# A change to a kernel

A Trainium2 kernel in Tile. Each change is traced through the code before it is run; then its result is given, and at the end why.

## The inputs

From the reference program:

~~~python
D_MODEL = 1024
BATCH = 1
SEQ = 1024
DEPTH = 1
DEC_BATCH = 1
DEC_SEQ = 512
PAST_LEN = 128
GRID_W = 64
N_MEM = 256
EPS = 1e-6
POOL_GROUPS = 4
POOL_GROUP_DIM = D_MODEL // 8
POOL_WIDTH = POOL_GROUPS * POOL_GROUP_DIM
POOL_WINDOWS = (2, 4, 8, 16)
N_HEADS = 8
N_KV_HEADS = 2
HEAD_DIM = 64
ATTN_WIDTH = N_HEADS * HEAD_DIM
KV_WIDTH = N_KV_HEADS * HEAD_DIM
AXIS_DIM = HEAD_DIM // 2
ROPE_THETA = 10000.0
Q_BLOCK = 128
N_X_HEADS = 4
X_HEAD_DIM = D_MODEL // 8
X_WIDTH = N_X_HEADS * X_HEAD_DIM
N_BRANCH = 3
BRANCH_WIDTH = 512
IN_WIDTHS = (POOL_WIDTH, POOL_WIDTH, ATTN_WIDTH, KV_WIDTH, KV_WIDTH, ATTN_WIDTH, X_WIDTH, X_WIDTH, N_BRANCH * D_MODEL)
IN_DIM = 2 * POOL_WIDTH + 2 * ATTN_WIDTH + 2 * KV_WIDTH + 2 * X_WIDTH + N_BRANCH * D_MODEL
kernel_name = "hybrid_pool_gqa_xattn_gated_encoder"
_drawn_inputs = setup_inputs
def setup_inputs(seed: int = 0) -> dict:
    key = jax.random.key(seed)
    ks = jax.random.split(key, 20)
    f32 = jnp.float32
    nrm = lambda k, shape, s: (jax.random.normal(k, shape, f32) * s).astype(f32)
    return {
        "x_prompt": nrm(ks[0], (BATCH, SEQ, D_MODEL), 1.0),
        "x_sample": nrm(ks[1], (DEC_BATCH, DEC_SEQ, D_MODEL), 1.0),
        "mem_prompt": nrm(ks[2], (BATCH, N_MEM, D_MODEL), 1.0),
        "mem_sample": nrm(ks[3], (DEC_BATCH, N_MEM, D_MODEL), 1.0),
        "ln_pre": 1.0 + nrm(ks[4], (D_MODEL,), 0.02),
        "ln_post": 1.0 + nrm(ks[5], (D_MODEL,), 0.02),
        "ln_mem": 1.0 + nrm(ks[6], (D_MODEL,), 0.02),
        "w_in": nrm(ks[7], (D_MODEL, IN_DIM), D_MODEL ** -0.5),
        "b_merge": nrm(ks[8], (N_BRANCH, D_MODEL), 0.01),
        "q_norm": 1.0 + nrm(ks[9], (HEAD_DIM,), 0.02),
        "k_norm": 1.0 + nrm(ks[10], (HEAD_DIM,), 0.02),
        "w_pool": nrm(ks[11], (POOL_GROUPS, POOL_GROUP_DIM, POOL_GROUP_DIM), POOL_GROUP_DIM ** -0.5),
        "pool_scale": 1.0 + nrm(ks[12], (POOL_WIDTH,), 0.1),
        "w_mem_kv": nrm(ks[13], (D_MODEL, 2 * X_WIDTH), D_MODEL ** -0.5),
        "w_branch": nrm(ks[14], (N_BRANCH, BRANCH_WIDTH, D_MODEL), BRANCH_WIDTH ** -0.5),
        "w_out": nrm(ks[15], (D_MODEL, D_MODEL), D_MODEL ** -0.5),
    }
def setup_inputs(seed=0):
    import zlib
    import numpy as np
    out = dict(_drawn_inputs(seed))
    spreads = {}
    factors = {'ln_pre': 2.683,
     'ln_post': 10.634,
     'ln_mem': 8.0,
     'b_merge': 23.477,
     'q_norm': 8.0,
     'k_norm': 8.0}
    for name, (base, spread) in spreads.items():
        noise = np.random.default_rng([zlib.crc32(name.encode()), seed]).standard_normal(out[name].shape)
        drawn = base * np.exp(spread * noise) if base else spread * noise
        out[name] = __import__('jax').numpy.asarray(drawn.astype(out[name].dtype))
    for name, factor in factors.items():
        out[name] = (out[name] * factor).astype(out[name].dtype)
    return out
~~~

## The kernel

This version passes the check below.

~~~python
from contextlib import ExitStack
import numpy as np
import concourse.bass as bass
import concourse.tile as tile
from concourse import mybir
from concourse._compat import with_exitstack
from concourse.masks import make_identity
F32 = mybir.dt.float32
F32R = mybir.dt.float32r
AF = mybir.ActivationFunctionType
ALU = mybir.AluOpType
AX = mybir.AxisListType
P = 128
D = 1024
KC = D // P
BLK = 512
TT = BLK // P
NH, NG, HD = 8, 2, 64
NXH, XHD, NMEM = 4, 128, 256
WINDOWS = (2, 4, 8, 16)
EPS = 1e-6
PAD = 8
OFF = dict(pool_in=0, pool_gate=512, q=1024, k=1536, v=1664, attn_gate=1792, xq=2304, x_gate=2816, merge=3328)
TILES = {}
def _name(key):
    TILES[key] = len(TILES)
for _f in ("pool_in", "pool_gate", "attn_gate", "xq", "x_gate"):
    for _c in range(4):
        _name((_f, _c))
for _n in range(3):
    for _c in range(8):
        _name(("merge", _n, _c))
for _c in range(4):
    _name(("q", _c))
for _c in range(2):
    _name(("kv", _c))
for _n in range(3):
    for _c in range(4):
        _name(("branch", _n, _c))
for _h in range(4):
    for _c in range(2):
        _name(("out", _h, _c))
for _c in range(4):
    _name(("mk", _c))
for _c in range(4):
    _name(("mv", _c))
_name(("pool", 0))
@with_exitstack
def encoder_kernel(ctx: ExitStack, tc, wt, xs, ms, cols, rows, rope, edge, ys):
    nc = tc.nc
    v, act, pool, pe = nc.vector, nc.scalar, nc.gpsimd, nc.tensor
    const = ctx.enter_context(tc.tile_pool(name="const", bufs=1))
    sb = ctx.enter_context(tc.tile_pool(name="sb", bufs=1))
    st = ctx.enter_context(tc.tile_pool(name="st", bufs=8))
    ps = ctx.enter_context(tc.tile_pool(name="ps", bufs=1, space=bass.MemoryType.PSUM))
    count = [0]
    cost = [0.0]
    def nm(s):
        count[0] += 1
        return f"{s}_{count[0]}"
    def U(dt=F32):
        return sb.tile([P, D], dt, tag="u", bufs=NU, name=nm("u"))
    def HT():
        return sb.tile([P, BLK], F32R, tag="h", bufs=2 * KC, name=nm("h"))
    def PT(dt=F32R):
        return sb.tile([P, 2048], dt, tag="pt", bufs=NPT, name=nm("pt"))
    def HU(dt=F32):
        return sb.tile([P, BLK + 2 * PAD], dt, tag="hu", bufs=NHU, name=nm("hu"))
    def RAW():
        return sb.tile([P, D], F32, tag="raw", bufs=NRAW, name=nm("raw"))
    def A(dt=F32):
        return ps.tile([P, 1024], dt, tag="A", bufs=2, name=nm("A"))
    def B(dt=F32):
        return ps.tile([P, 512], dt, tag="B", bufs=4, name=nm("B"))
    def S(n):
        return st.tile([P, n], F32, tag=f"s{n}", name=nm("s"))
    def run(g):
        for _ in g:
            pass
    def weave(main, fill, share):
        owed = 0.0
        for _ in with_cost(main):
            owed += _ * share
            while owed > 0:
                c = cost[0]
                if next(fill, fill) is fill:
                    owed = -1e30
                    break
                owed -= cost[0] - c
        run(fill)
    def with_cost(g):
        c = cost[0]
        for _ in g:
            yield cost[0] - c
            c = cost[0]
        yield cost[0] - c
    def chain(*gs):
        for g in gs:
            yield from g
    def mm(out, l, r, **k):
        cost[0] += out.free_size() / 2.4
        pe.matmul(out, l, r, **k)
    def tr(out, x, i):
        cost[0] += 107 if i is ident else 56
        pe.transpose(out, x, i[:])
    def mm3(out, l, r, first, last):
        mm(out, l[0], r[0], start=first, stop=False)
        mm(out, l[0], r[1], start=False, stop=False)
        mm(out, l[1], r[0], start=False, stop=last)
    colt = const.tile([P, 44], F32, name="colt")
    nc.sync.dma_start(colt[:], cols)
    ident = const.tile([P, P], F32, name="ident")
    make_identity(nc, ident)
    identr = const.tile([P, P], F32R, name="identr")
    v.tensor_copy(identr[:], ident[:])
    mhalf = const.tile([P, 8], F32, name="mhalf")
    v.memset(mhalf[:], -0.5)
    halo = const.tile([P, 4, PAD], F32, name="halo")
    def late_constants():
        ropet = const.tile([P, 2, 8, HD // 2], F32, name="ropet")
        nc.sync.dma_start(ropet[:].rearrange("p s t d -> p (s t d)"), rope)
        gains = const.tile([P, 2, HD], F32, name="gains")
        nc.sync.dma_start(gains[:].rearrange("p i d -> p (i d)"), rows[0:1, D:D + 128].partition_broadcast(P))
        v.tensor_scalar_mul(gains[:, 0], gains[:, 0], HD ** -0.5)
        lnpost = const.tile([P, D], F32, name="lnpost")
        nc.sync.dma_start(lnpost[:], rows[0:1, 0:D].partition_broadcast(P))
        edget = const.tile([P, 64], F32, name="edget")
        nc.sync.dma_start(edget[:], edge)
        return ropet, gains, lnpost, edget
    def lo_of(out, x, hi):
        v.tensor_tensor(out, x, hi.bitcast(F32), op=ALU.subtract)
    def weights(*key):
        raw = RAW()
        nc.sync.dma_start(raw[:], wt[TILES[key]])
        hi = sb.tile([P, D], F32R, tag="whi", bufs=NW, name=nm("whi"))
        lo = sb.tile([P, D], F32R, tag="wlo", bufs=NW, name=nm("wlo"))
        pool.tensor_scalar(hi[:], raw[:], 1.0, 1.0, op0=ALU.mult, op1=ALU.mult)
        lo_of(lo[:], raw[:], hi[:])
        return hi, lo
    def rstd_of(ss, n, scale):
        r = S(n)
        pool.tensor_scalar(r[:], ss, scale, EPS, op0=ALU.mult, op1=ALU.add)
        pool.tensor_tensor(r[:], r[:], mhalf[:, :n], op=ALU.pow)
        return r
    def norm_rows(src, first=False):
        x, xn, ss = U() if first else RAW(), U(), S(1)
        nc.sync.dma_start(x[:], src)
        act.activation(xn[:], x[:], AF.Square, accum_out=ss[:])
        r = rstd_of(ss[:], 1, 1.0 / D)
        v.tensor_scalar_mul(xn[:], x[:], r[:])
        return xn
    def split_T(src, ntok, gcol, outs):
        for k in range(KC):
            tp = B()
            for t in range(ntok // P):
                tr(tp[:, t * P:(t + 1) * P], src[t][:, k * P:(k + 1) * P], ident)
            g = colt[:, gcol + k:gcol + k + 1]
            hi, lo = outs(k)
            act.activation(hi, tp[:, :ntok], AF.Identity, scale=g)
            v.scalar_tensor_tensor(lo, tp[:, :ntok], g, hi.bitcast(F32), op0=ALU.mult, op1=ALU.subtract)
            yield
    def h_phase(src, h, first=False):
        xn = []
        for t in range(TT):
            xn.append(norm_rows(src[t * P:(t + 1) * P, :], first))
            yield
        def outs(k):
            h.append((HT(), HT()))
            return h[k][0][:], h[k][1][:]
        yield from split_T(xn, BLK, 0, outs)
    def chunk(out, w, h, n=slice(None)):
        for k in range(KC):
            s = slice(k * P, (k + 1) * P)
            mm3(out, (w[0][:, s], w[1][:, s]), (h[k][0][:, n], h[k][1][:, n]), k == 0, k == KC - 1)
            if k % 2:
                yield
    def silu(h, field, c, out):
        b = B()
        yield from chunk(b[:], weights(field, c), h)
        act.activation(out, b[:], AF.Sigmoid)
        v.tensor_tensor(out, b[:], out, op=ALU.mult)
    def silus(h, field, outs):
        for c in range(4):
            if c % 2 == 0:
                outs.append(U())
            yield from silu(h, field, c, outs[c // 2][:, (c % 2) * BLK:(c % 2 + 1) * BLK])
    def split_pair(x):
        t = PT()
        tv = t[:].rearrange("p (c s n) -> p c s n", c=2, s=2)
        xv = x.rearrange("p (c n) -> p c n", c=2)
        act.activation(tv[:, :, 0], xv, AF.Copy)
        lo_of(tv[:, :, 1], xv, tv[:, :, 0])
        return [(tv[:, c, 0], tv[:, c, 1]) for c in range(2)]
    def rope_norm(src, nt, nh, i, t0):
        n = nt * nh
        shape, hshape = [P, nt, nh, HD], [P, nt, nh, HD // 2]
        def view(x):
            return x.rearrange("p (t h d) -> p t h d", t=nt, h=nh)
        ss = S(8)
        t = U()
        qn, t2 = view(t[:, 0:n * HD]), view(t[:, 512:512 + n * HD])
        act.activation(t2, src, AF.Square)
        v.reduce_sum(ss[:, :n].rearrange("p (t h) -> p t h", t=nt), t2, axis=AX.X)
        r = rstd_of(ss[:, :n], n, 1.0 / HD)
        v.tensor_tensor(qn, src, r[:].rearrange("p (t h) -> p t h", t=nt).unsqueeze(3).broadcast_to(shape), op=ALU.mult)
        g = gains[:, i].unsqueeze(1).unsqueeze(1).broadcast_to(shape)
        pool.tensor_tensor(qn, qn, g, op=ALU.mult)
        C, Sn = [ropet[:, x, t0:t0 + nt].unsqueeze(2).broadcast_to(hshape) for x in range(2)]
        ev, od = slice(0, 32), slice(32, 64)
        v.tensor_tensor(t2[:, :, :, ev], qn[:, :, :, od], Sn, op=ALU.mult)
        v.tensor_tensor(t2[:, :, :, od], qn[:, :, :, ev], Sn, op=ALU.mult)
        for x in (ev, od):
            pool.tensor_tensor(qn[:, :, :, x], qn[:, :, :, x], C, op=ALU.mult)
        v.tensor_tensor(qn[:, :, :, ev], qn[:, :, :, ev], t2[:, :, :, ev], op=ALU.subtract)
        v.tensor_tensor(qn[:, :, :, od], qn[:, :, :, od], t2[:, :, :, od], op=ALU.add)
        return qn
    def kv_phase(h, b, kt, vt):
        a = A()
        av = a[:].rearrange("p (t n) -> p t n", t=TT)
        for half in range(2):
            w = weights("kv", half)
            for kk in range(4):
                k = half * 4 + kk
                s = slice(kk * 256, kk * 256 + 256)
                for t in range(TT):
                    ts = slice(t * P, (t + 1) * P)
                    mm3(av[:, t], (h[k][0][:, ts], h[k][1][:, ts]), (w[0][:, s], w[1][:, s]),
                        k == 0 and t % 2 == 0, k == KC - 1 and t % 2 == 1)
                yield
        vv = vt[:, b * TT:(b + 1) * TT]
        src = av[:, :, 128:256].rearrange("p t (g d) -> p t g d", g=NG)
        act.activation(vv[:, :, :, 0], src, AF.Copy)
        lo_of(vv[:, :, :, 1], src, vv[:, :, :, 0])
        rot = rope_norm(av[:, :, 0:128].rearrange("p t (g d) -> p t g d", g=NG), TT, NG, 1, b * TT)
        ss = U(F32R), U(F32R)
        dv = [s[:].rearrange("p (t g r d) -> p t g r d", t=TT, g=NG, r=2) for s in ss]
        for i in range(2):
            act.activation(dv[0][:, :, :, i], rot, AF.Copy)
            lo_of(dv[1][:, :, :, i], rot, dv[0][:, :, :, i])
        yield
        for g in range(NG):
            for s in range(2):
                tp = B(F32R)
                for t in range(TT):
                    tr(tp[:, t * P:(t + 1) * P], dv[s][:, t, g].rearrange("p r d -> p (r d)"), identr)
                act.activation(kt[g][s][:, b * BLK:(b + 1) * BLK], tp[:], AF.Copy)
            yield
    def halo_phase(h):
        b = B()
        for c in range(4):
            yield from chunk(b[:, c * PAD:(c + 1) * PAD], weights("pool_in", c), h, slice(0, PAD))
        act.activation(halo[:].rearrange("p c n -> p (c n)"), b[:, :4 * PAD], AF.Copy)
    def pool_phase(h, b, nb, out):
        raw = RAW()
        nc.sync.dma_start(raw[:, :512], wt[TILES[("pool", 0)], :, :512])
        wp = U(F32R)
        w = wp[:].rearrange("p (s n) -> p s n", s=2)
        pool.tensor_scalar(w[:, 0], raw[:, :512], 1.0, 1.0, op0=ALU.mult, op1=ALU.mult)
        lo_of(w[:, 1], raw[:, :512], w[:, 0])
        gates, mixed = [], []
        def project(c):
            gate = gates[c // 2][:, (c % 2) * BLK:(c % 2 + 1) * BLK]
            o = B()
            s = slice(c * P, (c + 1) * P)
            mm3(o[:], (w[:, 0, s], w[:, 1, s]), mixed[c], True, True)
            v.scalar_tensor_tensor(gate, o[:], colt[:, 40 + c:41 + c], gate, op0=ALU.mult, op1=ALU.mult)
            if c % 2:
                out.extend(split_pair(gates[c // 2][:]))
        for c, win in enumerate(WINDOWS):
            ut, t = HU(), HU()
            bt = B()
            yield from chunk(bt[:], weights("pool_in", c), h)
            n = BLK + 2 * PAD
            act.activation(ut[:, PAD:PAD + BLK], bt[:], AF.Copy)
            for edge_, s in ((b == 0, slice(0, PAD)), (b == nb - 1, slice(PAD + BLK, n))):
                if edge_:
                    v.memset(ut[:, s], 0.0)
                else:
                    v.tensor_copy(ut[:, s], halo[:, c])
            if b < nb - 1:
                v.tensor_copy(halo[:, c], ut[:, BLK:BLK + PAD])
            cur, width = ut, 1
            while width < win:
                v.tensor_tensor(t[:, :n - width], cur[:, :n - width], cur[:, width:n], op=ALU.add)
                cur, n, width = t, n - width, width * 2
            lo = PAD - win // 2
            f = edget[:, c * 16:c * 16 + 16]
            left, right = win // 2, win // 2 - 1
            if b == 0:
                v.tensor_tensor(t[:, lo:lo + left], t[:, lo:lo + left], f[:, :left], op=ALU.mult)
            if b == nb - 1 and right:
                e = lo + BLK
                v.tensor_tensor(t[:, e - right:e], t[:, e - right:e], f[:, 8:8 + right], op=ALU.mult)
            mix = t[:, lo:lo + BLK]
            v.scalar_tensor_tensor(mix, mix, 1.0 / win, ut[:, PAD:PAD + BLK], op0=ALU.mult, op1=ALU.subtract)
            if c % 2 == 0:
                gates.append(U())
            yield from silu(h, "pool_gate", c, gates[c // 2][:, (c % 2) * BLK:(c % 2 + 1) * BLK])
            m = U(F32R)
            mh, ml = m[:, 0:BLK], m[:, BLK:2 * BLK]
            act.activation(mh, mix, AF.Copy)
            lo_of(ml, mix, mh)
            mixed.append((mh, ml))
            if c:
                project(c - 1)
            yield
        project(3)
    def mem_phase(src, out):
        xn = [norm_rows(src[t * P:(t + 1) * P, :]) for t in range(2)]
        mt = PT(), PT()
        m = [[t[:, k * 256:(k + 1) * 256] for t in mt] for k in range(KC)]
        yield from split_T(xn, NMEM, 8, lambda k: m[k])
        mk = [sb.tile([P, 1024], F32R, tag="mkv", bufs=4, name=nm("mk")) for _ in range(2)]
        mv = [sb.tile([P, 1024], F32R, tag="mkv", bufs=4, name=nm("mv")) for _ in range(2)]
        for c in range(0, 4, 2):
            bt = B()
            for i in range(2):
                yield from chunk(bt[:, i * 256:(i + 1) * 256], weights("mk", c + i), m)
            o = slice(c * 256, c * 256 + 512)
            act.activation(mk[0][:, o], bt[:], AF.Copy)
            lo_of(mk[1][:, o], bt[:], mk[0][:, o])
        b = B(), B()
        for kk in range(4):
            w = weights("mv", kk)
            for i in range(2):
                k = kk * 2 + i
                for t in range(2):
                    ts = slice(t * P, (t + 1) * P)
                    mm3(b[t][:], (m[k][0][:, ts], m[k][1][:, ts]),
                        (w[0][:, i * 512:(i + 1) * 512], w[1][:, i * 512:(i + 1) * 512]), k == 0, k == KC - 1)
                yield
        for t in range(2):
            o = slice(t * 512, t * 512 + 512)
            act.activation(mv[0][:, o], b[t][:], AF.Copy)
            lo_of(mv[1][:, o], b[t][:], mv[0][:, o])
        out += [mk, mv]
    def q_phase(h, b, qs):
        aq = A(), A()
        for kk in range(4):
            w = weights("q", kk)
            for i in range(2):
                k = kk * 2 + i
                s = slice(i * 512, i * 512 + 512)
                for t in range(TT):
                    ts = slice(t * P, (t + 1) * P)
                    mm3(aq[t // 2][:, (t % 2) * 512:(t % 2 + 1) * 512], (h[k][0][:, ts], h[k][1][:, ts]), (w[0][:, s], w[1][:, s]), k == 0, k == KC - 1)
                yield
        ds = []
        for t in range(TT):
            src = aq[t // 2][:, (t % 2) * 512:(t % 2 + 1) * 512].rearrange("p (o h d) -> p o h d", o=1, h=NH)
            rot = rope_norm(src, 1, NH, 0, b * TT + t)
            d = U(F32R)
            dv = d[:].rearrange("p (o h s d) -> p o h s d", o=1, h=NH, s=2)
            act.activation(dv[:, :, :, 0], rot, AF.Copy)
            lo_of(dv[:, :, :, 1], rot, dv[:, :, :, 0])
            yield
            q = U(F32R)
            for i in range(2):
                tp = B(F32R)
                for hd in range(4):
                    o = (i * 4 + hd) * P
                    tr(tp[:, hd * P:(hd + 1) * P], d[:, o:o + P], identr)
                act.activation(q[:, i * 512:(i + 1) * 512], tp[:], AF.Copy)
            qs.append(q)
            yield
    def attention(qs, kt, vt, L, gates):
        nch = L // P
        units = [(jp, hd, j) for jp in range(TT // 2) for hd in range(NH) for j in range(2)]
        state = {}
        def scores(i):
            jp, hd, j = units[i]
            g = hd // (NH // NG)
            q = qs[jp * 2 + j][:, hd * P:(hd + 1) * P]
            a = A()
            for n in range(L // 512):
                ns = slice(n * 512, n * 512 + 512)
                mm(a[:, ns], q, kt[g][0][:, ns], start=True, stop=False)
                mm(a[:, ns], q, kt[g][1][:, ns], start=False, stop=True)
            mx, sm, rc = S(1), S(1), S(1)
            v.reduce_max(mx[:], a[:, :L], axis=AX.X, negate=True)
            p = U()
            act.activation(p[:, :L], a[:, :L], AF.Exp, bias=mx[:], accum_out=sm[:])
            v.reciprocal(rc[:], sm[:])
            pool.tensor_scalar(p[:, :L], p[:, :L], rc[:], 1.0, op0=ALU.mult, op1=ALU.mult)
            state[i] = p
        def turn(i):
            jp, hd, j = units[i]
            p = state.pop(i)
            if j == 0:
                state["pt", i // 2] = PT(), PT()
            pv = [t[:, :nch * 256].rearrange("p (c j n) -> p c j n", c=nch, j=2) for t in state["pt", i // 2]]
            tp = A()
            for c in range(nch):
                tr(tp[:, c * P:(c + 1) * P], p[:, c * P:(c + 1) * P], ident)
            tv = tp[:, :L].rearrange("p (c n) -> p c n", c=nch)
            act.activation(pv[0][:, :, j], tv, AF.Copy)
            lo_of(pv[1][:, :, j], tv, pv[0][:, :, j])
        def values(i):
            jp, hd, _ = units[i]
            g = hd // (NH // NG)
            pts = state.pop(("pt", i // 2))
            o = B()
            for c in range(nch):
                for s in range(2):
                    mm(o[:, :256], vt[:, c, g].rearrange("p s d -> p (s d)"), pts[s][:, c * 256:(c + 1) * 256],
                       start=(c == 0 and s == 0), stop=(c == nch - 1 and s == 1))
            r = slice((hd % 2) * 64, (hd % 2) * 64 + 64)
            ot = HU()
            act.activation(ot[r, :256], o[64:128, :256], AF.Copy)
            v.tensor_tensor(ot[r, :256], o[0:64, :256], ot[r, :256], op=ALU.add)
            c = hd // 2
            gs = gates[c // 2][r, (c % 2) * BLK + jp * 256:(c % 2) * BLK + jp * 256 + 256]
            pool.tensor_tensor(gs, gs, ot[r, :256], op=ALU.mult)
        n = len(units)
        for i in range(n + 2):
            if i < n:
                scores(i)
                yield
            if 0 <= i - 1 < n:
                turn(i - 1)
                yield
            if i >= 2 and i % 2 == 1:
                values(i - 2)
                yield
    def cross_in(h, xqs, gates):
        yield from silus(h, "x_gate", gates)
        for c in range(NXH):
            bt = B()
            yield from chunk(bt[:], weights("xq", c), h)
            xq = U(F32R)
            qh, ql = xq[:, 0:BLK], xq[:, BLK:2 * BLK]
            act.activation(qh, bt[:], AF.Copy, scale=XHD ** -0.5)
            v.scalar_tensor_tensor(ql, bt[:], XHD ** -0.5, qh.bitcast(F32), op0=ALU.mult, op1=ALU.subtract)
            xqs.append((qh, ql))
    def cross(xqs, gates, mk, mv, out):
        state = {}
        def scores(c):
            qh, ql = xqs[c]
            a = A()
            ms_ = slice(c * NMEM, (c + 1) * NMEM)
            for t in range(TT):
                ts = slice(t * P, (t + 1) * P)
                mm3(a[:, t * 256:(t + 1) * 256], (qh[:, ts], ql[:, ts]), (mk[0][:, ms_], mk[1][:, ms_]), True, True)
            mx, sm, rc = S(4), S(4), S(4)
            v.reduce_max(mx[:], a[:].rearrange("p (t n) -> p t n", t=TT), axis=AX.X, negate=True)
            p = U()
            for t in range(TT):
                ns = slice(t * 256, t * 256 + 256)
                act.activation(p[:, ns], a[:, ns], AF.Exp, bias=mx[:, t:t + 1], accum_out=sm[:, t:t + 1])
            v.reciprocal(rc[:], sm[:])
            for t in range(TT):
                ns = slice(t * 256, t * 256 + 256)
                pool.tensor_scalar(p[:, ns], p[:, ns], rc[:, t:t + 1], 1.0, op0=ALU.mult, op1=ALU.mult)
            state[c] = p
        def turn(c):
            p = state[c]
            tp = A()
            for m in range(2):
                for t in range(TT):
                    tr(tp[:, m * 512 + t * P:m * 512 + (t + 1) * P], p[:, t * 256 + m * P:t * 256 + (m + 1) * P], ident)
            pt = PT()
            act.activation(pt[:, 0:1024], tp[:], AF.Copy)
            lo_of(pt[:, 1024:2048], tp[:], pt[:, 0:1024])
            state[c] = pt
        def values(c):
            pt = state.pop(c)
            o = B()
            for m in range(2):
                s = slice(m * 512 + c * XHD, m * 512 + (c + 1) * XHD)
                mm3(o[:], (mv[0][:, s], mv[1][:, s]), (pt[:, m * 512:(m + 1) * 512], pt[:, 1024 + m * 512:1024 + (m + 1) * 512]), m == 0, m == 1)
            g = gates[c // 2][:, (c % 2) * BLK:(c % 2 + 1) * BLK]
            v.tensor_tensor(g, o[:], g, op=ALU.mult)
            if c % 2:
                out.extend(split_pair(gates[c // 2][:]))
        for i in range(NXH + 2):
            if i < NXH:
                scores(i)
                yield
            if 0 <= i - 1 < NXH:
                turn(i - 1)
                yield
            if i >= 2:
                values(i - 2)
                yield
    def merge(h, n, br, acc, merged):
        for d in range(KC):
            w = weights("branch", n, d // 2) if d % 2 == 0 else w
            lg = B()
            yield from chunk(lg[:], weights("merge", n, d), h)
            sg = HU()[:, :BLK]
            act.activation(sg, lg[:], AF.Sigmoid, bias=colt[:, 16 + n * 8 + d:17 + n * 8 + d])
            pj = B()
            for k in range(4):
                s = slice((d % 2) * 512 + k * P, (d % 2) * 512 + (k + 1) * P)
                mm3(pj[:], (w[0][:, s], w[1][:, s]), br[k], k == 0, k == 3)
            yield
            if d % 2 == 0 and len(acc) < 4:
                acc.append(U())
                fresh = True
            at = acc[d // 2][:, (d % 2) * BLK:(d % 2 + 1) * BLK]
            if n == ORDER[0]:
                v.tensor_tensor(at, pj[:], sg, op=ALU.mult)
            else:
                v.tensor_tensor(sg, pj[:], sg, op=ALU.mult)
                pool.tensor_tensor(at, at, sg, op=ALU.add)
            if n == ORDER[-1] and d % 2:
                x = acc[d // 2][:]
                mh, ml = U(F32R), U(F32R)
                act.activation(mh[:], x, AF.Copy)
                lo_of(ml[:], x, mh[:])
                for i in range(2):
                    bs = slice(i * BLK, (i + 1) * BLK)
                    merged.append((mh[:, bs], ml[:, bs]))
            yield
    def out_phase(merged, src, dst):
        y = [PT(F32) for _ in range(2)]
        yv = [t[:].rearrange("p (t n) -> p t n", t=2) for t in y]
        for qt in range(4):
            ws = [weights("out", qt, c) for c in range(2)]
            a = A()
            for t in range(TT):
                ts = slice(t * P, (t + 1) * P)
                for k in range(KC):
                    s = slice((k % 4) * 256, (k % 4) * 256 + 256)
                    w = ws[k // 4]
                    mm3(a[:, t * 256:(t + 1) * 256], (merged[k][0][:, ts], merged[k][1][:, ts]), (w[0][:, s], w[1][:, s]), k == 0, k == KC - 1)
                yield
                act.activation(yv[t // 2][:, t % 2, qt * 256:(qt + 1) * 256], a[:, t * 256:(t + 1) * 256], AF.Copy)
        for t in range(TT):
            yt = yv[t // 2][:, t % 2]
            x, o, ss = RAW(), U(), S(1)
            nc.sync.dma_start(x[:], src[t * P:(t + 1) * P, :])
            act.activation(o[:], yt, AF.Square, accum_out=ss[:])
            r = rstd_of(ss[:], 1, 1.0 / D)
            v.scalar_tensor_tensor(o[:], yt, r[:], lnpost[:], op0=ALU.mult, op1=ALU.mult)
            v.tensor_tensor(o[:], o[:], x[:], op=ALU.add)
            nc.sync.dma_start(dst[t * P:(t + 1) * P, :], o[:])
    def block(x, b):
        return x[b * BLK:(b + 1) * BLK, :]
    units = [(g, b) for g in range(len(xs)) for b in range(xs[g].shape[0] // BLK)]
    h = []
    run(h_phase(block(xs[0], xs[0].shape[0] // BLK - 1), h, True))
    ropet, gains, lnpost, edget = late_constants()
    for ui, (g, b) in enumerate(units):
        x, y = xs[g], ys[g]
        L = x.shape[0]
        nb = L // BLK
        if b == 0:
            kt = [[sb.tile([P, 1024], F32R, tag="kt", bufs=4, name=nm("kt")) for _ in range(2)] for _ in range(NG)]
            vt = sb.tile([P, 8, NG, 2, HD], F32R, tag="vt", bufs=1, name=nm("vt"))
            mem = []
            if nb > 1:
                run(kv_phase(h, 1, kt, vt))
                run(halo_phase(h))
                h = []
                weave(mem_phase(ms[g], mem), h_phase(block(x, 0), h), 0.5)
            run(kv_phase(h, b, kt, vt))
        gates = []
        run(silus(h, "attn_gate", gates))
        qs = []
        run(q_phase(h, b, qs))
        br = []
        if nb == 1:
            weave(pool_phase(h, b, nb, br), mem_phase(ms[g], mem), 0.5)
        else:
            run(pool_phase(h, b, nb, br))
        acc, merged = [], []
        weave(attention(qs, kt, vt, L, gates), merge(h, 0, br, acc, None), 0.75 * 1024 / L)
        xqs, xg = [], []
        run(cross_in(h, xqs, xg))
        br = split_pair(gates[0][:]) + split_pair(gates[1][:])
        br2 = []
        weave(cross(xqs, xg, *mem, br2), merge(h, 1, br, acc, None), 4.0)
        run(merge(h, 2, br2, acc, merged))
        if ui + 1 < len(units):
            gn, bn = units[ui + 1]
            nbn = xs[gn].shape[0] // BLK
            h = []
            weave(out_phase(merged, block(x, b), block(y, b)), h_phase(block(xs[gn], 1 if nbn > 1 else bn), h), 0.2)
        else:
            run(out_phase(merged, block(x, b), block(y, b)))
ORDER = (0, 1, 2)
NU, NRAW, NW, NPT, NHU = 13, 3, 3, 5, 6
def _pack(w_in, w_mem_kv, w_branch, w_out, w_pool):
    perm = np.concatenate([np.arange(0, HD, 2), np.arange(1, HD, 2)])
    def heads(off, n):
        return np.concatenate([off + h * HD + perm for h in range(n)])
    def fm(w, off):
        return w[:, off:off + P].reshape(KC, P, P).transpose(1, 0, 2).reshape(P, D)
    def rowsof(w, k0, nk):
        return w[k0 * P:(k0 + nk) * P].reshape(nk, P, -1).transpose(1, 0, 2).reshape(P, -1)
    wt = np.zeros((len(TILES), P, D), np.float32)
    for key, i in TILES.items():
        f = key[0]
        if f in ("pool_in", "pool_gate", "attn_gate", "xq", "x_gate"):
            wt[i] = fm(w_in, OFF[f] + key[1] * P)
        elif f == "merge":
            wt[i] = fm(w_in, OFF[f] + key[1] * D + key[2] * P)
        elif f == "q":
            wt[i] = rowsof(w_in[:, heads(OFF["q"], NH)], key[1] * 2, 2)
        elif f == "kv":
            c = np.concatenate([heads(OFF["k"], NG), np.arange(OFF["v"], OFF["v"] + P)])
            wt[i] = rowsof(w_in[:, c], key[1] * 4, 4)
        elif f == "branch":
            n, dp = key[1], key[2]
            w = w_branch[n][:, dp * 256:(dp + 1) * 256].reshape(4, P, 2, P)
            wt[i] = w.transpose(1, 2, 0, 3).reshape(P, D)
        elif f == "out":
            wt[i] = rowsof(w_out[:, key[1] * 256:(key[1] + 1) * 256], key[2] * 4, 4)
        elif f == "mk":
            wt[i] = fm(w_mem_kv, key[1] * P)
        elif f == "mv":
            wt[i] = rowsof(w_mem_kv[:, 512:], key[1] * 2, 2)
        elif f == "pool":
            wt[i, :, :512] = w_pool.transpose(1, 0, 2).reshape(P, 512)
    return wt, perm
def kernel(**inputs):
    import concourse.bacc as _bacc
    import concourse.tile as _tile
    from concourse.bass_utils import run_bass_kernel_spmd as _run
    a = {k: np.asarray(x) for k, x in inputs.items()}
    wt, perm = _pack(a["w_in"], a["w_mem_kv"], a["w_branch"], a["w_out"], a["w_pool"])
    cols = np.concatenate([a["ln_pre"].reshape(8, P).T, a["ln_mem"].reshape(8, P).T, a["b_merge"].reshape(24, P).T,
                           a["pool_scale"].reshape(4, P).T], axis=1)
    rows = np.concatenate([a["ln_post"], a["q_norm"][perm], a["k_norm"][perm]])[None]
    f = np.float32
    t = np.arange(1024)
    inv = f(10000.0) ** (-np.arange(0, 32, 2, dtype=f) / f(32))
    ang = np.concatenate([(t // 64).astype(f)[:, None] * inv, (t % 64).astype(f)[:, None] * inv], axis=-1)
    c, s = np.cos(ang), np.sin(ang)
    rope = np.stack([c, s]).reshape(2, 8, P, HD // 2).transpose(2, 0, 1, 3).reshape(P, 512)
    edge = np.ones((4, 2, 8), f)
    for g, w in enumerate(WINDOWS):
        for i in range(w // 2):
            edge[g, 0, i] = f(w) / f(i + w // 2)
        for i in range(w // 2 - 1):
            edge[g, 1, i] = f(w) / f(w - 1 - i)
    edge = np.broadcast_to(edge.reshape(1, 64), (P, 64))
    ins = {"wt": wt, "x_sample": a["x_sample"][0], "x_prompt": a["x_prompt"][0], "mem_sample": a["mem_sample"][0],
           "mem_prompt": a["mem_prompt"][0], "cols": cols, "rows": rows, "rope": rope, "edge": edge}
    ins = {k: np.ascontiguousarray(x) for k, x in ins.items()}
    nc = _bacc.Bacc("TRN2", target_bir_lowering=False, num_devices=1, dynamic_dma_scratch_size=1024)
    h = {k: nc.dram_tensor(k, x.shape, mybir.dt.from_np(x.dtype), kind="ExternalInput").ap() for k, x in ins.items()}
    y = {k: nc.dram_tensor(k, (n, D), F32, kind="ExternalOutput").ap() for k, n in (("y_sample", 512), ("y_prompt", 1024))}
    with _tile.TileContext(nc, schedule_with_timeline_sim=True) as tc:
        encoder_kernel(tc, h["wt"], [h["x_sample"], h["x_prompt"]], [h["mem_sample"], h["mem_prompt"]],
                       h["cols"], h["rows"], h["rope"], h["edge"], [y["y_sample"], y["y_prompt"]])
    r = _run(nc, [ins], core_ids=[0]).results[0]
    return r["y_prompt"][None], r["y_sample"][None]
~~~

## The check

Each version is built for the chip and then run in the instruction-level simulator with its race detector on. The run must end, and the outputs must be finite and agree with the reference within bounds. A version can fail by a data race, a semaphore race, a deadlock, NaN or inf, wrong values, a read of memory that it has not written, or a refusal by the build. The simulator fills memory that was never written with NaN and refuses most reads of bytes that still belong to an earlier tile. Tile gives a tile its slot at its first write; tiles of one tag take their slots in the order in which the code first writes them, while other ready work may be reordered; a deadlock over slots is found when the kernel is built.

## Change 1, to the kernel above

~~~diff
--- before.py
+++ after.py
@@ -642,7 +642,7 @@
     nc = _bacc.Bacc("TRN2", target_bir_lowering=False, num_devices=1, dynamic_dma_scratch_size=1024)
     h = {k: nc.dram_tensor(k, x.shape, mybir.dt.from_np(x.dtype), kind="ExternalInput").ap() for k, x in ins.items()}
     y = {k: nc.dram_tensor(k, (n, D), F32, kind="ExternalOutput").ap() for k, n in (("y_sample", 512), ("y_prompt", 1024))}
-    with _tile.TileContext(nc, schedule_with_timeline_sim=True) as tc:
+    with _tile.TileContext(nc, linearize=True) as tc:
         encoder_kernel(tc, h["wt"], [h["x_sample"], h["x_prompt"]], [h["mem_sample"], h["mem_prompt"]],
                        h["cols"], h["rows"], h["rope"], h["edge"], [y["y_sample"], y["y_prompt"]])
     r = _run(nc, [ins], core_ids=[0]).results[0]
~~~

### Trace

1. The diff has one hunk: `TileContext(nc, schedule_with_timeline_sim=True)` becomes `TileContext(nc, linearize=True)`. No shape, index, operand or pool size changes. What changes is the order in which instructions are issued, and with it when slots are requested, for every tag of `sb`, `st` and `ps`: u 13, h 16, pt 5, hu 6, raw 3, whi/wlo 3, A 2, B 4, s* 8, mkv 4, kt 4, vt 1.

2. Meaning of the flag. The body of `linearize` is not printed. By its name, instructions keep the order in which the code writes them. The earlier mode could run ready work ahead of an instruction that lacked a slot. The question becomes whether, at each first write in written order, some slot of its tag has had all its readers already written.

3. Prologue, u. `norm_rows(first=True)` takes x and xn; four xn plus one x makes 5. `split_T` then fills 16 h tiles, exactly `2 * KC`. Raw tiles are consumed inside the call that makes them, so 3 suffice.

4. kv_phase and q_phase. kv uses one A and about three u tiles. In q_phase `aq = A(), A()` takes both A slots and nothing else asks for A until the last rope_norm has read them. The u count is gates 2, qs 4, t and d: 8. Both fit.

5. Unit 0, pool_phase woven with mem_phase (nb == 1). For u: gates 2, qs 4, wp 1, pool gates 2, m 2 (`project(c - 1)` follows the next m), mem xn 2. That is at most 13 of 13. For pt: `mt = PT(), PT()` 2 and two from `split_pair`: 4 of 5. B: one of the pool's plus at most two of mem's. Weights: one each. Written order is feasible here.

6. Attention woven with merge(0), tags other than pt. u: gates 2, qs 4, two p (scores(i) precedes turn(i-1)), acc 4: 12 of 13. A: scores reads its `a` before the yield, and turn does the same. B: values uses one, merge one or two. S(1) tiles are used within one call. Weights: branch w plus merge chunk is 2 of 3. All fit.

7. The same weave, pt. On entry `br` holds four pairs made by two `split_pair` calls, so 2 PT are live, and merge reads `br[k]` for every d from 0 to 7. The mem tiles `mt` have had their last reads.
 - i=0: scores(0).
 - i=1: scores(1), turn(0). `if j == 0: state["pt", i // 2] = PT(), PT()` brings pt to 4.
 - i=2: scores(2), turn(1), which fills j=1 of pair 0. values is not called, since `i % 2 == 1` is false.
 - i=3: scores(3), then turn(2), where j is 0 and two more PT are made. Only then comes values(1), which reads pair 0.

8. Slots at turn(2): br 2, pair 0 2, hi of pair 1 takes the fifth through `act.activation(pv[0][:, :, j], tv, AF.Copy)`. Next `lo_of(pv[1][:, :, j], ...)` first-writes the sixth tile. `NPT` is 5.

9. Could br already be finished there, releasing two? For L=512 a scores costs 2*512/2.4 = 427 and a turn 4*107 = 428. Up to turn(2) that is four scores and at most three turns, about 3000, times share 0.75*1024/512 = 1.5, about 4500 of fill. One d of merge costs 24*213 for the chunk plus 12*213 for the branch, about 7700. So merge(0) is still in d=0, and br is read through d=7. It is live.

10. Under the old mode values(1) depends on turn(0), turn(1), vt and the attention gates, and takes its own B and HU, not a pt slot. It can be ordered before the blocked lo write, which frees pair 0. In written order values(1) stands behind `lo_of` of turn(2), while `lo_of` waits for pair 0's last reader, values(1), or for br's readers, also written later. That closes a cycle.

11. Remaining places, briefly. Cross turns take one PT each plus br 2 and br2 up to 2. At i=3, turn(2) comes before values(1): pt of c=1 and c=2, br 2 makes 4; at values(1) br2 adds 2 more while c=1 has been used for its matmuls, so br 2 + c=2 + br2 2 = 5. out_phase needs 2. Numerics and hazards are untouched, as Tile still generates the semaphores.

12. Weighing: the one finding is pt needing six slots against five at the first turn(2), on unit 0, certain whenever order is strictly as written. The doubt is only the flag's unseen body. The forecast is a deadlock over slots found while the kernel is built.

Verdict before the run: it deadlocks (chance of passing: 9 in 100).

### Result

The version deadlocked.

~~~text
DeadlockException: Deadlock detected!
Tile pt_258_1445 (needed by I-1452, InstTensorTensor from kernel.py::131) is waiting for a slot of tag 'pt' of pool 'sb' (bufs=5); all of that tag's slots are held by pt_205_1206, pt_225_1340, pt_243_1388, pt_244_1389, pt_257_1444.
If the tiles on a line above must be live at the same time, raise bufs= for their tag or give some of them another tag.
  line 645, in kernel: with _tile.TileContext(nc, linearize=True) as tc:
~~~

## Trying a fix

Steps 7, 8 and 10 found this fault: `pt_258_1445` is the lo tile of pair 1, `pt_257_1444` its hi tile, `pt_243_1388` and `pt_244_1389` pair 0, `pt_205_1206` and `pt_225_1340` are `br`. Written order needs `values(i - 2)` before `turn(i - 1)`.

~~~diff
--- before.py
+++ after.py
@@ -417,9 +417,9 @@
                 scores(i)
                 yield
+            if i >= 2 and i % 2 == 1:
+                values(i - 2)
+                yield
             if 0 <= i - 1 < n:
                 turn(i - 1)
-                yield
-            if i >= 2 and i % 2 == 1:
-                values(i - 2)
                 yield
     def cross_in(h, xqs, gates):
~~~

At i=3, `values(1)` now reads pair 0, complete since `turn(1)` at i=2, before `turn(2)` makes pair 1. The peak is `br` 2 plus one pair, 4 of 5, and SBUF does not grow. The last `values(31)` still follows `turn(31)`. Recounted in written order, cross peaks at 5 pt slots and u at 13, both exactly full; a miscount there or in units 1 and 2 is the main risk. Chance of passing: 88 in 100.

The patched version passed the check.

The run confirms that unit order with five `pt` slots; it does not show the peaks, and the patched version was not run on a chip. The patch cures the fault and keeps `linearize=True`. It gives up issuing `turn(i - 1)` ahead of `values(i - 2)`. `cross` has the older order and still fits, so it needs no mending. The forecast's "u at 13" is false: the `xn` of `mem_phase` die during `c` = 0, and the peak is 12.

## Why change 1 failed

The deciding rule is read from the message and the flag's name, since its body is not printed: with `linearize=True` no later reader passes a write that waits for a slot, so need in written order must fit `bufs`. Before the change, `values(1)` could be scheduled ahead of the blocked write, which protected these lines.

On a chip. The build stops while the instructions are being ordered, so no program exists and nothing reaches a chip.

The trace in hindsight. The forecast was right. Steps 7 to 9 decided it.

Step 4: "gates 2, qs 4, t and d: 8" is false; `t` is last read before the fourth `q` is written, so the peak is 7.

Step 6: merge using "one or two" `B` is false; the Sigmoid reads `lg` before `pj` is written, so one. Its `u` count of 12 is a bound and not the peak of that weave: by the code's own costs, `merge` has made only two of the four `acc` tiles when `qs[0]` and `qs[1]` have their last reads, so at most 10 are live at once.

Step 11: "br2 adds 2 more" at `values(1)` is false; one `split_pair` makes one `PT`, giving br 2, c=2 and br2 1, so 4. The peak of 5 comes at `turn(3)`: br 2, br2 1, c=2, c=3. It still fits, and the patched version, which leaves `cross` as it was, passed.

Steps 2 and 10 guessed the unseen flag's meaning; both results support that guess.

To carry over. When a change makes Tile keep written order, recount each tag's live tiles at every first write in that order, woven phases included, and look for a needed reader written after the blocked write.
